# A change to a kernel

A Trainium2 kernel in raw Bass. Each change is traced through the code before it is run; then its result is given, and at the end why.

## The inputs

From the reference program:

~~~python
D_MODEL = 1024
BATCH = 1
SEQ = 256
DEPTH = 2
GRID_W = 64
CTX_LEN = 256
N_MOD = 9
D_FF = 2816
RMS_EPS = 1e-6
NEG_INF = -1e30
ROPE_THETA = 10000.0
N_MIX_GROUPS = 4
GROUP_W = D_MODEL // N_MIX_GROUPS
MIX_W = N_MIX_GROUPS * GROUP_W
MLA_HEADS = 4
MLA_NOPE = 64
MLA_ROPE = 32
MLA_V = GROUP_W // MLA_HEADS
MLA_Q_LORA = 256
MLA_KV_LORA = 128
MLA_QBLK = 128
NAT_HEADS = 4
NAT_HD = GROUP_W // NAT_HEADS
NAT_KR = 8
NAT_KC = 16
GDN_HEADS = 4
GDN_DK = 64
GDN_DV = GROUP_W // GDN_HEADS
GDN_CHUNK = 64
SSM_HEADS = 4
SSM_P = GROUP_W // SSM_HEADS
SSM_GROUPS = 2
SSM_STATE = 128
SSM_CHUNK = 128
CONV_K = 5
MLA_COLS = MLA_Q_LORA + MLA_KV_LORA + MLA_ROPE
NAT_COLS = 3 * GROUP_W
GDN_QK = GDN_HEADS * GDN_DK
GDN_QKV = 2 * GDN_QK + GDN_HEADS * GDN_DV
GDN_COLS = GDN_QKV + GROUP_W + 4 * GDN_HEADS
SSM_XBC = GROUP_W + 2 * SSM_GROUPS * SSM_STATE
SSM_COLS = GROUP_W + SSM_XBC + 2 * SSM_HEADS
IN_COLS = MLA_COLS + NAT_COLS + GDN_COLS + SSM_COLS
~~~

The reference program's inputs, by name, type and shape:

~~~text
x: float32 [1, 256, 1024]
c: float32 [1, 1024]
ctx: float32 [1, 256, 1024]
c_ctx: float32 [1024]
w_mod: float32 [2, 1024, 9216]
b_mod: float32 [2, 9216]
norm_g: float32 [2, 6, 1024]
ffn1_w1: float32 [2, 1024, 2816]
ffn1_w3: float32 [2, 1024, 2816]
ffn1_w2: float32 [2, 2816, 1024]
ffn2_w1: float32 [2, 1024, 2816]
ffn2_w3: float32 [2, 1024, 2816]
ffn2_w2: float32 [2, 2816, 1024]
w_in: float32 [2, 1024, 3256]
w_out: float32 [2, 1024, 1024]
mla_gq: float32 [2, 256]
mla_gkv: float32 [2, 128]
mla_wuq: float32 [2, 256, 384]
mla_wukv: float32 [2, 128, 512]
mla_gout: float32 [2, 256]
nat_rpb: float32 [2, 4, 15, 31]
nat_gout: float32 [2, 256]
gdn_conv_w: float32 [2, 5, 768]
gdn_a_log: float32 [2, 2, 4]
gdn_dt_bias: float32 [2, 2, 4]
gdn_gnorm: float32 [2, 64]
ssm_conv_w: float32 [2, 5, 768]
ssm_conv_b: float32 [2, 768]
ssm_a_log: float32 [2, 2, 4]
ssm_dt_bias: float32 [2, 2, 4]
ssm_d: float32 [2, 4]
ssm_gnorm: float32 [2, 256]
~~~

## The kernel

This version passes the check below. Parts that the changes do not touch are left out, as marked.

~~~python
from contextlib import ExitStack
import numpy as np
import concourse.bass as bass
from concourse import mybir
F32 = mybir.dt.float32
F32R = mybir.dt.float32r
ALU = mybir.AluOpType
ACT = mybir.ActivationFunctionType
AX = mybir.AxisListType.X
P = 128
RING = 4
SLOT = 8 * 272
EPS = 1e-6
NEG = -1e30
LEVELS = (5, 6)
C_IDENT, C_ONES, C_TRI, C_NEG, C_HALF, C_NATM = 0, 128, 256, 512, 768, 896
C_COS, C_SIN, C_ROT, C_PAIR, C_LEV = 960, 1216, 1472, 1504, 1536
C_FLIP = C_LEV + 2 * len(LEVELS) * P
C_DIR = C_FLIP + P
C_SEL = C_DIR + 2
C_TILE = C_SEL + 2
C_SPREAD = C_TILE + 4
C_END = C_SPREAD + 2 * P
def constants(grid_w, window, theta, rope, lat):
# ... lines 25 to 40 left out
    first = np.clip(q - window // 2, 0, grid_w - window)
# ... lines 42 to 66 left out
def trunk(nc, out, consts, x, c, ctx, c_ctx, w_mod, b_mod, norm_g, ffn1_w1, ffn1_w3, ffn1_w2,
# ... lines 68 to 70 left out
    LAYERS, D, _ = w_in.shape
    KC = D // P
    FF = ffn1_w1.shape[2]
    FB = FF // P
    LAT, CTX = x.shape[1], ctx.shape[1]
    T = LAT + CTX
    HALF = CTX
# ... lines 78 to 80 left out
    ROWS, RW = 4, 64
    NT = T // P
    MLA_SCALE, NAT_SCALE, GDN_SCALE = 96 ** -0.5, 64 ** -0.5, 64 ** -0.5
    PARTS = 2
    HB = FB // PARTS
    MOD_PIECES = NMOD * D // 256
    IN_PIECES = [[(1184, 256)], [(1440, 256)], [(1696, 256)], [(1952, 272)], [(2224, 256), (3248, 8)],
                 [(2480, 256)], [(2736, 256)], [(2992, 256)], [(0, 256)], [(256, 160)], [(416, 256)],
                 [(672, 256)], [(928, 256)]]
# ... lines 90 to 96 stand in the diff
    MOD_AFTER = {("up0", 0, 0): ("ffn0", 0), ("up1", 0, 0): ("ffn1", 0)}
    GAP_BEFORE = {("in", 0): ("gap0", 0), ("up0", 0, 1): ("gap1", 0), ("up0", 1, 0): ("gap2", 0),
                  ("in", 1): ("gap0", 1)}
    for l in range(LAYERS):
        stages += [((name, l, 0), count, True) for name, count in FFN_PIECES]
# ... lines 102 to 104 left out
    PIECES, SPLIT, SPLIT_PIECE = {}, [], []
# ... lines 106 to 110 left out
    for name, count, is_split in stages:
        for j in range(count):
# ... lines 113 to 115 left out
            if name in GAP_BEFORE and j == 0:
                for _ in range(MOD_PLAN[GAP_BEFORE[name]]):
                    next_piece(GAP_BEFORE[name], False)
# ... lines 119 to 125 stand in the diff
        if place is None or not 1 <= j <= MOD_PLAN[place]:
            return None
        return MOD_FIRST[place] + j - 1
    es = ExitStack()
    with es:
        ARENA = 30336
# ... lines 132 to 135 left out
        uT = sb("uT", [P, KC, T])
        cst_at = -(-nc.sbuf_base // 32) * 32
        cst = sb("cst", [P, C_END])
        ident_r = nc.alloc_sbuf_tensor_at("ident_r", [P, P], F32R, offset=cst_at + 4 * C_HALF)
        negmask_r = nc.alloc_sbuf_tensor_at("negmask_r", [P, 2, P], F32R, offset=cst_at + 4 * C_NEG)
        xT = sb("xT", [P, KC, T])
        ring = sb("ring", [P, RING, SLOT])
        prm = sb("prm", [P, LAYERS, 196])
        gpar = sb("gpar", [P, LAYERS, 36])
# ... lines 145 to 147 left out
        scT = sb("scT", [P, 2 * KC + 32])
# ... lines 149 to 155 left out
        ps = [es.enter_context(nc.psum_tensor(f"bank{b}", [P, 512], F32)) for b in range(8)]
        sems = {}
        def sem(name):
            if name not in sems:
                sems[name] = es.enter_context(nc.semaphore(name))
            return sems[name]
        ident = cst[:, C_IDENT:C_IDENT + P]
# ... lines 163 to 166 left out
        def view(at, *shape, parts=slice(0, P)):
            n = int(np.prod(shape))
            v = arena[parts, at:at + n]
            if len(shape) == 1:
                return v
            names = "abcd"[:len(shape)]
            return v.rearrange(f"p ({' '.join(names)}) -> p {' '.join(names)}",
                               **{k: s for k, s in zip(names, shape)})
        def rounded(name, at, *shape):
            return nc.alloc_sbuf_tensor_at(name, [P, *shape], F32R, offset=arena_at + 4 * at)
        uh, ul = rounded("uh", 0, KC, T), rounded("ul", 4096, KC, T)
        wh, wl = rounded("wh", 8192, 2, 2048), rounded("wl", 12288, 2, 2048)
        hh, hl = rounded("hh", 16384, HB, T), rounded("hl", 22016, HB, T)
        uTh, ul_in = rounded("uTh", ARENA, KC, T), rounded("ul_in", 15488, KC, T)
        wh_in, wl_in = rounded("wh_in", 19584, 2, SLOT), rounded("wl_in", 23936, 2, SLOT)
        sq = view(16384, KC, T)
        silu_t = view(27648, 2, T)
        sq_in, u_in = view(8192, KC, T), view(0, KC, T)
# ... lines 185 to 198 left out
        CIN = 4
# ... lines 200 to 233 left out
        tmp_s = view(27744, 2, 256)
        sc_s = uT[:, 4:6, :]
        xdt = uT[:, 6, :].rearrange("p (d n) -> p d n", d=2)
# ... lines 237 to 247 stand in the diff
        met = sem("met")
        def meeting(eng):
            count = [0]
            def meet():
                count[0] += 1
                eng.drain().then_inc(met, 1)
                eng.wait_ge(met, 4 * count[0])
            return meet
        def linked(eng, s):
            count = [0]
            def link(ins):
                count[0] += 1
                ins.then_inc(s, 1)
                eng.wait_ge(s, count[0])
# ... lines 262 to 269 left out
        row_copied, row_turned, mod_copied = sem("row_copied"), sem("row_turned"), sem("mod_copied")
        head_in = sem("head_in")
        cond_turned, cond_ready = sem("cond_turned"), sem("cond_ready")
        params_in, mla_w_in, nat_bias_in = sem("params_in"), sem("mla_w_in"), sem("nat_bias_in")
        setup_t, setup_copied = sem("setup_t"), sem("setup_copied")
        mod_ready = sem("mod_ready")
        x_ready, x_squared, x_scaled = sem("x_ready"), sem("x_squared"), sem("x_scaled")
        u_dve, u_act = sem("u_dve"), sem("u_act")
        sums_ready, rms_ready = sem("sums_ready"), sem("rms_ready")
# ... lines 279 to 283 left out
        UNITS = []
# ... lines 285 to 323 left out
        POST_BANK, PRE_BANK = 5, 4
# ... lines 325 to 330 left out
        def pre_halves(l, j):
            return halves(l, j == 2)
# ... lines 333 to 338 left out
        def wait_x(eng, q, m):
            if m in POOL_ADDS:
                eng.wait_ge(x_added, len(POOL_ADDS) * q + POOL_ADDS.index(m) + 1)
            else:
                eng.wait_ge(x_ready, (KC - len(POOL_ADDS)) * q + m + 1 - sum(a < m for a in POOL_ADDS))
# ... lines 344 to 355 left out
        def squares_of(j):
            return sq_in if j == 1 else sq
# ... lines 358 to 378 left out
        def _(sp):
            def piece(n, srcs):
                if n >= RING:
                    before = SPLIT[n - RING]
                    if before is None:
                        sp.wait_ge(mods_done, MOD_PIECE.index(n - RING) + 1)
                    else:
                        sp.wait_ge(wl_ready, before + 1)
                for dst, src in srcs:
                    sp.dma_start(dst, src).then_inc(weights_landed[n % RING], 16)
            def cols(n, k, w):
                return ring[:, n % RING, 0:k * w].rearrange("p (k w) -> p k w", k=k)
            def mod_piece(g):
                l, p = divmod(g, MOD_PIECES)
                n = MOD_PIECE[g]
                src = rows(w_mod[l])[:, :, p * 256:(p + 1) * 256]
                piece(n, [(cols(n, KC, 256)[:, h:h + 4, :], src[:, h:h + 4, :]) for h in (0, 4)])
            def mod_pieces(place, first=0, last=None):
                if place not in MOD_PLAN:
                    return
                for g in range(MOD_FIRST[place] + first, MOD_FIRST[place] + (last or MOD_PLAN[place])):
                    mod_piece(g)
            def up_srcs(w1, w3, part):
                def srcs(p, n):
                    dst = ring[:, n % RING, 0:2048].rearrange("p (w k n) -> p w k n", w=2, k=KC)
# ... lines 404 to 406 left out
            def down_srcs(w2, part):
                def srcs(p, n):
                    dst = cols(n, HB, P)
# ... lines 410 to 412 left out
            def ffn(l, f, w1, w3, w2):
                for part in range(PARTS):
                    up, down = up_srcs(rows(w1[l]), rows(w3[l]), part), down_srcs(rows(w2[l]), part)
                    for j, n in enumerate(PIECES[f"up{part}", l, f]):
                        piece(n, up(j, n))
                        if j == 0:
# ... lines 419 to 461 stand in the diff
                for j, ranges in enumerate(IN_PIECES):
                    n = PIECES["in", l][j]
                    dst = cols(n, KC, IN_WIDTH[j])
# ... lines 465 to 475 left out
                sp.dma_start(mlaw[:, 768:1280], mla_wukv[l]).then_inc(mla_w_in, 16)
                mod_pieces(("mix", l), last=RING)
                sp.wait_ge(pieces_done, SPLIT[PIECES["in", l][-1]] + 1)
                with nc.allow_non_contiguous_dma(reason="Toeplitz expansion of the window bias"):
                    for t in range(2):
                        for rq in range(2):
                            for h in range(NH):
                                at = ((l * NH + h) * 15 + 7 - (2 * t + rq)) * 31 + 15 - (RW - 1)
                                src = bass.AP(nat_rpb.tensor, at, [(1, RW), (31, ROWS), (1, RW)])
                                dst = natb[rq * RW:(rq + 1) * RW, t, h, :].rearrange("p (r k) -> p r k", r=ROWS)
                                sp.dma_start(dst, src).then_inc(nat_bias_in, 16)
                mod_pieces(("mix", l), first=RING)
                for j in range(OUT_PIECES):
                    n = PIECES["out", l][j]
                    dst = cols(n, KC, 256)
                    piece(n, [(dst[:, h:h + 4, :], wo[:, h:h + 4, j * 256:(j + 1) * 256]) for h in (0, 4)])
                ffn(l, 1, ffn2_w1, ffn2_w3, ffn2_w2)
            sp.wait_ge(sem("out_copied"), 4)
            sp.dma_start(out.rearrange("b (t p) n -> p (b t) n", p=P), view(0, 2, D)).then_inc(sem("stored"), 16)
            sp.wait_ge(sem("stored"), 16)
        @block.tensor
        def _(pe):
# ... lines 498 to 518 stand in the diff
                    turned = pe.matmul(bank[:, 256 + 2 * b:258 + 2 * b], mod_row[:, b * P:(b + 1) * P],
                                       cst[:, C_SEL:C_SEL + 2], start=True, stop=True)
# ... lines 521 to 532 stand in the diff
                def bank(g):
                    return ps[banks[(g - first) % len(banks)]]
                for g in range(first, last):
                    mod_product(g, bank(g), g if g == first else max(g - len(banks) + 1, first))
                    if g > first and len(banks) == 2:
                        mod_turn(g - 1, bank(g - 1))
                    if g == last - 1 or len(banks) == 1:
                        mod_turn(g, bank(g))
            def spread(n, bank, hs):
                pe.wait_ge(inverse_ready, n + 1)
                at = quadrants(hs)
                for i in tiles_of(hs):
                    last = pe.matmul(bank[:, i * P:(i + 1) * P],
                                     cst[at, C_TILE + i:C_TILE + i + 1].to_broadcast([P - at.start, P]),
                                     inverse[at, :], start=True, stop=True)
                last.then_inc(inverse_spread, 1)
            def token_sums(bank, squares, hs, first, last):
                for i in tiles_of(hs):
# ... lines 551 to 556 stand in the diff
                    pe.wait_ge(x_squared, 8 * (3 * l + j) + m + 1)
                    done = token_sums(ps[PRE_BANK], squares_of(j)[:, m, :], hs, m == 0, m == KC - 1)
                    if m == 2 and second[0] is not None:
                        mod_product(*second, second[0])
                    if m == 5 and second[0] is not None:
                        mod_turn(*second)
                done.then_inc(sums_ready, 1)
                if third[0] is not None:
                    mod_product(*third, third[0] - 1)
                spread(6 * l + 2 * j, ps[PRE_BANK], hs)
                if third[0] is not None:
                    mod_turn(*third)
            def postnorm(l, j, first):
# ... lines 570 to 576 left out
                token_sums(ps[POST_BANK], ysq_of(j), hs, False, True).then_inc(sums_ready, 1)
# ... lines 578 to 580 left out
            def gap(l, j):
                first, second, third = gap_mods(l, j)
# ... lines 583 to 590 left out
            def ffn(l, f, hs):
# ... lines 592 to 594 left out
                for part in range(PARTS):
                    g0 = FB * i + HB * part
                    for j, n in enumerate(PIECES[f"up{part}", l, f]):
                        b = SPLIT[n] % 2
                        pe.wait_ge(wl_ready, SPLIT[n] + 1)
# ... lines 600 to 603 left out
                        for g, k in order:
                            if fresh and g == 0:
                                wait_low(pe, l, 2 * f, k)
                            ws = slice((g * KC + k) * P, (g * KC + k + 1) * P)
                            last = split_product(ps[2 * (j % 2) + g][:, t0:T], (wh[:, b, ws], wl[:, b, ws]),
# ... lines 609 to 614 stand in the diff
                            mod_product(ffn_mod(l, f, part, j), ps[6], ffn_mod(l, f, part, j))
                    for j, n in enumerate(PIECES[f"down{part}", l, f]):
                        b = SPLIT[n] % 2
                        pe.wait_ge(wl_ready, SPLIT[n] + 1)
# ... lines 619 to 626 left out
            def proj(l):
                def product(n, k):
                    kind, j, c0, w, dest = UNITS[n]
# ... lines 630 to 641 left out
                pe.wait_ge(wl_ready, SPLIT[PIECES["in", l][0]] + 1)
# ... lines 643 to 649 left out
                for n in range(2, NU):
                    j = UNITS[n][1]
                    if j != UNITS[n - 1][1]:
                        pe.wait_ge(wl_ready, SPLIT[PIECES["in", l][j]] + 1)
# ... lines 654 to 926 left out
            def scan(l):
                for n in range(NT):
# ... lines 929 to 984 left out
                    pe.wait_ge(mod_copied, mods[1])
# ... lines 986 to 1024 left out
            def store():
                for m in range(KC):
                    wait_x(pe, 3 * LAYERS - 1, m)
                for t in range(2):
                    for i in range(2):
                        for m in range(4):
                            last = pe.transpose(ps[2 * t + i][:, m * P:(m + 1) * P],
                                                xT[:, 4 * i + m, CTX + t * P:CTX + (t + 1) * P], ident)
# ... lines 1033 to 1045 stand in the diff
                proj(l)
                meet()
                chunks(l)
# ... lines 1049 to 1058 left out
            store()
        @block.scalar
        def _(act):
# ... lines 1062 to 1080 stand in the diff
                    act.wait_ge(row_turned, g)
                A(mod_row[:, :], bank[:, 256:512], ACT.Copy).then_inc(row_copied, 1)
            def mod_column_out(g, bank):
                l, p = divmod(g, MOD_PIECES)
                act.wait_ge(row_turned, g + 1)
                A(modT[:, l, 2 * p:2 * p + 2, :], bank[:, 256:260].rearrange("p (b v) -> p b v", b=2),
                  ACT.Copy).then_inc(mod_copied, 1)
            def mod_work(first, last, banks=(6,)):
                def bank(g):
                    return ps[banks[(g - first) % len(banks)]]
                for g in range(first, last):
                    if g > first and len(banks) == 2:
                        mod_column_out(g - 1, bank(g - 1))
                    mod_row_out(g, bank(g))
                    if g == last - 1 or len(banks) == 1:
                        mod_column_out(g, bank(g))
            def round_piece(n, floats, high=wh):
                act.wait_ge(weights_landed[n % RING], 32 * (n // RING + 1))
                if SPLIT[n] >= 2:
                    act.wait_ge(pieces_done, SPLIT[n] - 1)
                A(high[:, SPLIT[n] % 2, 0:floats], ring[:, n % RING, 0:floats], ACT.Copy).then_inc(wh_ready, 1)
            def norm(n, bank, hs):
                act.wait_ge(sums_ready, n + 1)
                at = quadrants(hs)
                A(root[at, :], bank[at, 0:P], ACT.Sqrt, bias=epsc[at, 0:1], scale=1.0 / D).then_inc(rms_ready, 1)
# ... lines 1106 to 1114 left out
            def load_sqrt():
                A(small[:, 60:61], epsc[:, 0:1], ACT.Sqrt)
            def round_next(l, j):
# ... lines 1118 to 1120 left out
                if j2 == 1:
                    act.wait_ge(pieces_done, SPLIT[PIECES["down1", l, 0][-1]] + 1)
                    round_piece(PIECES["in", l2][0], KC * IN_WIDTH[0], wh_in)
                else:
                    round_piece(PIECES["up0", l2, j2 // 2][0], 2048)
            def prenorm(l, j, second=(None, None), third=(None, None)):
# ... lines 1127 to 1136 stand in the diff
                    if m == KC - 1 and second[0] is not None:
                        mod_column_out(*second)
# ... lines 1139 to 1144 stand in the diff
                        act.wait_ge(x_scaled, 8 * p + m + 1)
                        A(u[:, m, 0:CTX], u[:, m, 0:CTX], ACT.Identity, scale=gpre[:, j, m, 0:1],
                          bias=modT[:, l, 3 * j * KC + m, 0:1]).then_inc(u_act, 1)
                    act.wait_ge(u_dve, 8 * p + m + 1)
                    if 0 in hs:
                        act.wait_ge(u_act, 8 * p + m + 1)
                    A(high[:, m, t0:T], u[:, m, t0:T], ACT.Copy).then_inc(uh_ready, 1)
                    if m == 1 and third[0] is not None:
                        mod_column_out(*third)
            def gap(l, j):
                first, second, third = gap_mods(l, j)
# ... lines 1156 to 1165 left out
            def ffn(l, f, hs):
                t0 = HALF * hs[0]
                i = 2 * l + f
                for part in range(PARTS):
                    up, down = PIECES[f"up{part}", l, f], PIECES[f"down{part}", l, f]
                    g0 = FB * i + HB * part
                    for j in range(HB):
# ... lines 1173 to 1179 left out
                        act.wait_ge(gated, g0 + j + 1 + GATE_CREDIT)
                        A(hh[:, j, t0:T], silu_t[:, j % 2, t0:T], ACT.Copy).then_inc(hh_ready, 1)
                        if j and ffn_mod(l, f, part, j - 1) is not None:
# ... lines 1183 to 1188 stand in the diff
                        if j < KC - 1:
                            round_piece(down[j + 1], HB * P)
                        elif part + 1 < PARTS:
                            round_piece(PIECES[f"up{part + 1}", l, f][0], 2048)
# ... lines 1193 to 1196 left out
            def proj(l):
# ... lines 1198 to 1209 left out
                for n, (kind, j, c0, w, (to, b)) in enumerate(UNITS):
# ... lines 1211 to 1215 left out
                    if to == "cin":
# ... lines 1217 to 1219 left out
                        dst, src = cin[:, b % CIN, s0:2, 2:258], bank[:, :].rearrange("p (s n) -> p s n", s=2)[:, s0:2]
                    elif to == "krT":
                        dst, src = krT[64:96, :], bank[64:96, :]
                    elif to in ("cT", "nqkT"):
                        t0 = first_of(l, (to, b))
                        dst, src = {"cT": cT, "nqkT": nqkT}[to][:, b, t0:T], bank[:, t0:T]
                        scale = NAT_SCALE if to == "nqkT" and b < 2 else 1.0
                    else:
                        c1 = 256 if gates_only(l, (to, b)) else 0
                        dst = {"zgG": zgG, "zgS": zgS, "natv": natv}[to][:, b, c1:w]
                        src = bank[:, 0:w - c1]
                    A(dst, src, ACT.Copy, scale=scale).then_inc(proj_copied, 1)
# ... lines 1232 to 1382 left out
            def levels(l):
                def spread(dst, src, t):
                    for q in range(4):
                        o = slice(32 * q, 32 * q + 32)
                        at = src[o, :, :].rearrange("p x (d t h) -> p d t h x", d=2, t=NT)
                        last = A(dst.rearrange("p d (h n) -> p d h n", h=NH)[o, :, :, o], at[:, :, t], ACT.Copy)
                    return last
# ... lines 1390 to 1397 left out
                for t in range(NT):
                    w0 = (l * NT + t) * 2
                    for s in range(NLV):
                        c0 = w0 * NLV + 2 * s
                        for d in range(2):
                            act.wait_ge(sem("p1_ready"), c0 + d + 1)
                            A(P1[:, d, :], ps[2 + d][:, :], ACT.Copy).then_inc(sem("p1_copied"), 1)
# ... lines 1405 to 1429 left out
            def out_proj(l, hs):
                t0 = HALF * hs[0]
                for j in range(OUT_PIECES):
                    round_piece(PIECES["out", l][j], 2048)
                    if j == 0:
                        for m in range(KC):
                            A(uh[:, m, t0:T], uT[:, m, t0:T], ACT.Copy).then_inc(uh_ready, 1)
# ... lines 1437 to 1442 left out
            def store():
                for i in range(4):
                    act.wait_ge(sem("out_turned"), i + 1)
                    A(view(i * 512, 512), ps[i][:, :], ACT.Copy).then_inc(sem("out_copied"), 1)
            act.wait_ge(cond_turned, 1)
# ... lines 1448 to 1459 stand in the diff
                proj(l)
                meet()
                chunks(l)
# ... lines 1463 to 1473 left out
        def _(dve):
            meet = meeting(dve)
            link = linked(dve, sem("dve_link"))
            V = nc.vector
            TT, STT, TS = V.tensor_tensor, V.scalar_tensor_tensor, V.tensor_scalar
# ... lines 1479 to 1484 left out
            def setup():
                V.memset(epsc[:, 0:1], EPS)
                V.memset(epsc[:, 1:2], EPS * GDN_SCALE ** -2).then_inc(sem("const_set"), 1)
                for n in range(GATE_CREDIT):
                    V.memset(small[:, 52 + n:53 + n], 0.0).then_inc(gated, 1)
                    V.memset(small[:, 54 + n:55 + n], 0.0).then_inc(hl_ready, 1)
                for n in range(Y_CREDIT):
# ... lines 1492 to 1507 stand in the diff
                dve.wait_ge(mod_copied, MOD_PIECES * l + 12 * j + 8)
                both = modT[:, l, 3 * j * KC:(3 * j + 2) * KC, :]
                link(TT(both, both, wide(prm[:, l, 3 * j * KC:(3 * j + 2) * KC], 2), ALU.add))
                g = wide(prm[:, l, 72 + 2 * j * KC:72 + (2 * j + 1) * KC], 2)
                link(STT(gpre[:, j], part(l, 3 * j + 1), 1.0, g, ALU.add, ALU.mult))
                V.memset(small[:, 58:59], 0.0).then_inc(mod_ready, 1)
            def post_gains(l, j):
                dve.wait_ge(mod_copied, MOD_PIECES * l + 12 * j + 12)
# ... lines 1516 to 1519 left out
            def norm(n, hs):
                dve.wait_ge(rms_ready, n + 1)
                at = quadrants(hs)
                V.reciprocal(inverse[at, :], root[at, :]).then_inc(inverse_ready, 1)
            def split_in(l, j):
# ... lines 1525 to 1535 stand in the diff
                        if p:
                            wait_x(dve, p - 1, m)
                        TT(u[:, m, t0:T], xT[:, m, t0:T], ps[PRE_BANK][:, t0:T], ALU.mult).then_inc(x_scaled, 1)
                        dve.wait_ge(x_scaled, 8 * p + m + 1)
                        TS(u[:, m, CTX:T], u[:, m, CTX:T], gpre[:, j, m, 1:2],
                           modT[:, l, 3 * j * KC + m, 1:2], ALU.mult, ALU.add).then_inc(u_dve, 1)
                    if m % 2 == 1:
                        b = m - 1
                        dve.wait_ge(uh_ready, split_before(l, j) + b + 1)
                        TT(low[:, b, t0:T], u[:, b, t0:T], high[:, b, t0:T].bitcast(F32), ALU.subtract
                           ).then_inc(ul_ready, 1)
            def y_block(q, j, m, y1, y, t0):
# ... lines 1548 to 1550 left out
                dst = yacc if m == 0 else ysq_of(j)
                TT(dst[:, t0:T], y, y, ALU.mult).then_inc(y_sq, 1)
# ... lines 1553 to 1555 left out
            def postnorm(l, j, hs):
# ... lines 1557 to 1560 left out
                for m in range(KC + 1):
                    if m < KC:
                        y = uT[:, m, t0:T]
                        dve.wait_ge(y_gained, KC * q + m + 1)
                        TT(y, y, ps[POST_BANK][:, t0:T], ALU.mult).then_inc(y_scaled, 1)
                    if m and m - 1 not in POOL_ADDS:
                        dve.wait_ge(y_scaled, KC * q + m)
                        x = xT[:, m - 1, t0:T]
                        TT(x, x, uT[:, m - 1, t0:T], ALU.add).then_inc(x_ready, 1)
            def ffn(l, f, hs):
# ... lines 1571 to 1573 left out
                for part in range(PARTS):
                    up, down = PIECES[f"up{part}", l, f], PIECES[f"down{part}", l, f]
                    g0 = FB * i + HB * part
                    for j in range(HB):
                        if j < HB - 1:
                            split_rest(up[j + 1], 2048)
                        else:
                            split_rest(down[0], HB * P)
                        dve.wait_ge(pieces_done, SPLIT[up[j]] + 1)
                        dve.wait_ge(silu_done, g0 + j + 1)
                        ht = silu_t[:, j % 2, t0:T]
# ... lines 1585 to 1590 stand in the diff
                        if j < KC - 1:
                            split_rest(down[j + 1], HB * P)
                        elif part + 1 < PARTS:
                            split_rest(PIECES[f"up{part + 1}", l, f][0], 2048)
                        dve.wait_ge(pieces_done, SPLIT[down[j]] + 1)
                        y = uT[:, j, t0:T]
                        bank = ps[Y_BANKS[j % 2]][:, t0:T]
                        if part == 0:
                            V.tensor_copy(y, bank).then_inc(y_copied, 1)
# ... lines 1600 to 1604 left out
            def conv(l):
                dve.wait_ge(pads_zero, l + 1)
                for j in range(len(IN_PIECES)):
                    if j + 1 < len(IN_PIECES):
                        split_in(l, j + 1)
                    for b in [unit[4][1] for unit in UNITS if unit[1] == j and unit[4][0] == "cin"]:
                        dve.wait_ge(proj_copied, NU * l + CIN_UNIT[b] + 1)
                        s0 = first_of(l, ("cin", b)) // CTX
                        src = cin[:, b % CIN, s0:2, :]
                        dst = convT[:, b, :].rearrange("p (s n) -> p s n", s=2)[:, s0:2]
# ... lines 1615 to 1941 left out
            def add_out(n, ts, out_tm, from_state, within, tmp, egc, done):
                for d in range(2):
                    o = slice(d * 256, d * 256 + 256)
                    first = n % 2 == 0
                    dst = out_tm[:, ts[d], :]
# ... lines 1947 to 1955 left out
                last.then_inc(done, 1)
            def out_proj(l, hs):
# ... lines 1958 to 1965 left out
                for m in range(KC):
                    if m % 2 == 0 and m // 2 + 1 < OUT_PIECES:
                        split_rest(PIECES["out", l][m // 2 + 1], 2048)
                    dve.wait_ge(y_mixed, 8 * l + m + 1)
                    y = uT[:, m, t0:T]
                    V.tensor_copy(y, ps[Y_BANKS[m % 2]][:, t0:T]).then_inc(y_copied, 1)
# ... lines 1972 to 1981 stand in the diff
                meet()
                chunks(l)
                attention(l)
# ... lines 1985 to 1992 left out
        def _(pool):
            meet = meeting(pool)
# ... lines 1995 to 2001 left out
            def split_first(n, floats, parts=(wh, wl)):
                pool.wait_ge(wh_ready, SPLIT[n] + 1)
                pool.wait_ge(wl_ready, SPLIT[n])
                high, low = parts
                b = SPLIT[n] % 2
                G.tensor_tensor(low[:, b, 0:floats], ring[:, n % RING, 0:floats],
                                high[:, b, 0:floats].bitcast(F32), ALU.subtract).then_inc(wl_ready, 1)
            def postnorm(l, j, hs):
                t0 = HALF * hs[0]
                for m in POOL_ADDS:
                    pool.wait_ge(y_scaled, KC * (3 * l + j) + m + 1)
                    x = xT[:, m, t0:T]
                    G.tensor_tensor(x, x, uT[:, m, t0:T], ALU.add).then_inc(x_added, 1)
            def low_rest(l, j, t0, u, high, low):
                for m in range(1, KC, 2):
                    pool.wait_ge(uh_ready, split_before(l, j) + m + 1)
                    G.tensor_tensor(low[:, m, t0:T], u[:, m, t0:T], high[:, m, t0:T].bitcast(F32), ALU.subtract
                                    ).then_inc(ul_pool, 1)
# ... lines 2020 to 2028 stand in the diff
                split_first(PIECES["in", l][0], KC * IN_WIDTH[0], (wh_in, wl_in))
                postnorm(l, 0, post_halves(l, 0))
                prenorm(l, 1)
# ... lines 2032 to 2103 left out
    consts = constants(grid_w=64, window=16, theta=10000.0, rope=32, lat=inputs['x'].shape[1])
# ... lines 2105 to 2110 left out
~~~

## The check

Each version is built for the chip and then run in the instruction-level simulator with its race detector on. The run must end, and the outputs must be finite and agree with the reference within bounds. A version can fail by a data race, a semaphore race, a deadlock, NaN or inf, wrong values, a read of memory that it has not written, or a refusal by the build. The simulator fills memory that was never written with NaN and refuses most reads of bytes that still belong to an earlier tile.

## Change 1, to the kernel above

~~~diff
--- before.py
+++ after.py
@@ -90,7 +90,7 @@
     IN_WIDTH = [sum(w for _, w in ranges) for ranges in IN_PIECES]
     OUT_PIECES = D // 256
     FFN_PIECES = [(f"{way}{part}", count) for part in range(PARTS) for way, count in (("up", HB), ("down", KC))]
-    MOD_PLAN = {("start", 0): 8, ("ffn0", 0): 9, ("ffn1", 0): 3, ("gap0", 0): 3, ("mix", 0): 27, ("gap1", 0): 3,
+    MOD_PLAN = {("start", 0): RING, ("spare", 0): 4, ("ffn0", 0): 9, ("ffn1", 0): 3, ("gap0", 0): 3, ("mix", 0): 27, ("gap1", 0): 3,
                 ("gap2", 0): 3, ("gap0", 1): 3, ("mix", 1): 13}
     assert sum(MOD_PLAN.values()) == LAYERS * MOD_PIECES
     stages = [(("start", 0), MOD_PLAN["start", 0], False)]
@@ -119,7 +119,7 @@
     MOD_FIRST, MOD_PIECE = {}, []
     for place, count in MOD_PLAN.items():
         MOD_FIRST[place] = len(MOD_PIECE)
-        MOD_PIECE += PIECES[place]
+        MOD_PIECE += PIECES.get(place, [None] * count)
     FIRST_PIECES = [PIECES[name][0] for name in PIECES if name[0] in ("up0", "in")]
     def ffn_mod(l, f, part, j):
         place = MOD_AFTER.get((f"up{part}", l, f))
@@ -237,11 +237,13 @@
         xdc = uT[:, 7, :].rearrange("p (d n) -> p d n", d=2)
         fin_sq = view(20576, 2, NT, 256)
         xin = view(0, NT, D)
-        prow = view(4096, LAYERS, 2, P)
-        crow = view(4608, P)
+        prow = view(29184, LAYERS, 2, P)
+        crow = view(29696, P)
+        spare = view(8192, 4, 2048)
         uTf = uT[:, :, :].rearrange("p k t -> p (k t)")
-        HEAD_DMAS, PARAM_DMAS = 4, 1 + NT + LAYERS * 17
-        START_EARLY = 8
+        HEAD_DMAS, MOD_PARAM_DMAS, PARAM_DMAS = 4, LAYERS * 2, 2 + LAYERS * 15
+        START_MODS = MOD_PLAN["start", 0] + MOD_PLAN["spare", 0]
+        SETUP_AFTER = 9
         def rows(w):
             return w.rearrange("(k p) n -> p k n", p=P)
         weights_landed = [sem(f"weights_landed{s}") for s in range(RING)]
@@ -419,43 +421,54 @@
                             mod_pieces(GAP_BEFORE.get((f"up{part}", l, f)))
                         if ffn_mod(l, f, part, j) is not None:
                             mod_piece(ffn_mod(l, f, part, j))
+                        if (l, f, part, j) == (0, 0, 0, 4):
+                            params()
                     for j, n in enumerate(PIECES[f"down{part}", l, f]):
                         piece(n, down(j, n))
-            sp.dma_start(cst[:, 0:C_LEV], consts[:, 0:C_LEV]).then_inc(head_in, 16)
-            sp.dma_start(cst[:, C_FLIP:C_END], consts[:, C_FLIP:C_END]).then_inc(head_in, 16)
+            sp.dma_start(cst[:, 0:C_TRI], consts[:, 0:C_TRI]).then_inc(head_in, 16)
+            sp.dma_start(cst[:, C_DIR:C_END], consts[:, C_DIR:C_END]).then_inc(head_in, 16)
             sp.dma_start(crow[0:8, :], c_ctx.rearrange("(k p) -> k p", p=P)).then_inc(head_in, 16)
             sp.dma_start(crow[8:16, :], c[0].rearrange("(k p) -> k p", p=P)).then_inc(head_in, 16)
-            mod_pieces(("start", 0), last=RING)
             for t in range(NT):
                 src = (ctx if t < 2 else x)[0, (t % 2) * P:(t % 2 + 1) * P, :]
-                sp.dma_start(xin[:, t, :], src).then_inc(params_in, 16)
-            dmas = NT
+                sp.dma_start(xin[:, t, :], src).then_inc(sem("x_in"), 16)
+            mod_pieces(("start", 0))
             for l in range(LAYERS):
-                a, b = prow[:, l, 0, :], prow[:, l, 1, :]
-                rows_of = [(a[0:72], b_mod[l].rearrange("(m p) -> m p", p=P)),
-                           (a[72:120], norm_g[l].rearrange("j (m p) -> (j m) p", p=P)),
-                           (b[0:30], gdn_conv_w[l].rearrange("k (m p) -> (k m) p", p=P)),
-                           (b[30:60], ssm_conv_w[l].rearrange("k (m p) -> (k m) p", p=P)),
-                           (b[60:66], ssm_conv_b[l].rearrange("(m p) -> m p", p=P)),
-                           (b[66:68], mla_gq[l].rearrange("(m p) -> m p", p=P)),
-                           (b[68:69], mla_gkv[l].rearrange("(m p) -> m p", p=P)),
-                           (b[69:71], mla_gout[l].rearrange("(m p) -> m p", p=P)),
-                           (b[71:73], nat_gout[l].rearrange("(m p) -> m p", p=P)),
-                           (b[73:75], ssm_gnorm[l].rearrange("(m p) -> m p", p=P)),
-                           (b[75:76, 0:64], gdn_gnorm[l].rearrange("(m p) -> m p", p=64)),
-                           (b[75:76, 64:128], gdn_gnorm[l].rearrange("(m p) -> m p", p=64))]
-                for at, gp, sp_ in ((0, gdn_dt_bias, ssm_dt_bias), (16, gdn_a_log, ssm_a_log)):
-                    for kind, par in enumerate((gp, sp_)):
-                        dst = gpar[:, l, at:at + 16].rearrange("p (d k h) -> p d k h", d=2, k=2)[:, :, kind, :]
-                        rows_of.append((dst, par[l].partition_broadcast(P)))
-                rows_of.append((gpar[:, l, 32:36], ssm_d[l].partition_broadcast(P)))
-                for dst, src in rows_of:
-                    sp.dma_start(dst, src).then_inc(params_in, 16)
-                dmas += len(rows_of)
-            sp.dma_start(cst[:, C_LEV:C_FLIP], consts[:, C_LEV:C_FLIP]).then_inc(params_in, 16)
-            dmas += 1
-            assert dmas == PARAM_DMAS
-            mod_pieces(("start", 0), first=RING)
+                a = prow[:, l, 0, :]
+                for dst, src in ((a[0:72], b_mod[l].rearrange("(m p) -> m p", p=P)),
+                                 (a[72:120], norm_g[l].rearrange("j (m p) -> (j m) p", p=P))):
+                    sp.dma_start(dst, src).then_inc(sem("mod_params_in"), 16)
+            for i in range(MOD_PLAN["spare", 0]):
+                g = MOD_FIRST["spare", 0] + i
+                src = rows(w_mod[0])[:, :, g * 256:(g + 1) * 256]
+                dst = spare[:, i, :].rearrange("p (k w) -> p k w", k=KC)
+                for h in (0, 4):
+                    sp.dma_start(dst[:, h:h + 4, :], src[:, h:h + 4, :]).then_inc(sem(f"spare_landed{i}"), 16)
+            def params():
+                dmas = 2
+                sp.dma_start(cst[:, C_TRI:C_LEV], consts[:, C_TRI:C_LEV]).then_inc(params_in, 16)
+                sp.dma_start(cst[:, C_LEV:C_DIR], consts[:, C_LEV:C_DIR]).then_inc(params_in, 16)
+                for l in range(LAYERS):
+                    b = prow[:, l, 1, :]
+                    rows_of = [(b[0:30], gdn_conv_w[l].rearrange("k (m p) -> (k m) p", p=P)),
+                               (b[30:60], ssm_conv_w[l].rearrange("k (m p) -> (k m) p", p=P)),
+                               (b[60:66], ssm_conv_b[l].rearrange("(m p) -> m p", p=P)),
+                               (b[66:68], mla_gq[l].rearrange("(m p) -> m p", p=P)),
+                               (b[68:69], mla_gkv[l].rearrange("(m p) -> m p", p=P)),
+                               (b[69:71], mla_gout[l].rearrange("(m p) -> m p", p=P)),
+                               (b[71:73], nat_gout[l].rearrange("(m p) -> m p", p=P)),
+                               (b[73:75], ssm_gnorm[l].rearrange("(m p) -> m p", p=P)),
+                               (b[75:76, 0:64], gdn_gnorm[l].rearrange("(m p) -> m p", p=64)),
+                               (b[75:76, 64:128], gdn_gnorm[l].rearrange("(m p) -> m p", p=64))]
+                    for at, gp, sp_ in ((0, gdn_dt_bias, ssm_dt_bias), (16, gdn_a_log, ssm_a_log)):
+                        for kind, par in enumerate((gp, sp_)):
+                            dst = gpar[:, l, at:at + 16].rearrange("p (d k h) -> p d k h", d=2, k=2)[:, :, kind, :]
+                            rows_of.append((dst, par[l].partition_broadcast(P)))
+                    rows_of.append((gpar[:, l, 32:36], ssm_d[l].partition_broadcast(P)))
+                    for dst, src in rows_of:
+                        sp.dma_start(dst, src).then_inc(params_in, 16)
+                    dmas += len(rows_of)
+                assert dmas == PARAM_DMAS
             for l in range(LAYERS):
                 ffn(l, 0, ffn1_w1, ffn1_w3, ffn1_w2)
                 wi, wo = rows(w_in[l]), rows(w_out[l])
@@ -498,21 +511,21 @@
             meet = meeting(pe)
             def landed(n):
                 pe.wait_ge(weights_landed[n % RING], 32 * (n // RING + 1))
-            def setup():
-                pe.wait_ge(params_in, 16 * PARAM_DMAS)
-                pe.wait_ge(mod_copied, START_EARLY)
-                for l in range(LAYERS):
-                    for r, (at, n) in enumerate(((0, 120), (120, 76))):
-                        last = pe.transpose(ps[0][:, l * 196 + at:l * 196 + at + n], prow[0:n, l, r, :],
-                                            ident[0:n, 0:n])
-                last.then_inc(setup_t, 1)
+            def setup_x():
+                pe.wait_ge(sem("x_in"), 16 * NT)
                 for m in range(KC):
-                    if m == 6:
-                        pe.wait_ge(setup_copied, 1)
+                    if m >= 6:
+                        pe.wait_ge(sem("x_copied"), m - 5)
                     for t in range(NT):
-                        last = pe.transpose(ps[(2 + m) % 8][:, t * P:(t + 1) * P],
+                        last = pe.transpose(ps[2 + m % 6][:, t * P:(t + 1) * P],
                                             xin[:, t, m * P:(m + 1) * P], ident)
                     last.then_inc(setup_t, 1)
+            def setup_params(r, bank):
+                width = (120, 76)[r]
+                for l in range(LAYERS):
+                    last = pe.transpose(bank[:, l * width:(l + 1) * width], prow[0:width, l, r, :],
+                                        ident[0:width, 0:width])
+                last.then_inc(sem("params_turned"), 1)
             def mod_turn(g, bank):
                 pe.wait_ge(row_copied, g + 1)
                 for b in range(2):
@@ -521,12 +534,18 @@
                 turned.then_inc(row_turned, 1)
             def mod_product(g, bank, bank_free):
                 n = MOD_PIECE[g]
-                landed(n)
+                if n is None:
+                    i = g - MOD_FIRST["spare", 0]
+                    pe.wait_ge(sem(f"spare_landed{i}"), 32)
+                    weights = spare[:, i, :]
+                else:
+                    landed(n)
+                    weights = ring[:, n % RING, :]
                 if bank_free:
                     pe.wait_ge(mod_copied, bank_free)
                 for k in range(KC):
                     at = slice(32 * (k % 4), 32 * (k % 4) + 32)
-                    product = pe.matmul(bank[at, 256:512], scT[:, 2 * k:2 * k + 32], ring[:, n % RING, k * 256:(k + 1) * 256],
+                    product = pe.matmul(bank[at, 256:512], scT[:, 2 * k:2 * k + 32], weights[:, k * 256:(k + 1) * 256],
                                         start=k < 4, stop=k >= 4)
                 product.then_inc(mods_done, 1)
             def mod_work(first, last, banks=(6,)):
@@ -551,6 +570,11 @@
                     done = pe.matmul(bank[32 * i:32 * i + 32, 0:P], ones[:, 0:32], squares[:, i * P:(i + 1) * P],
                                      start=first, stop=last)
                 return done
+            def start_sums():
+                for m in range(KC):
+                    pe.wait_ge(x_squared, m + 1)
+                    done = token_sums(ps[PRE_BANK], squares_of(0)[:, m, :], (0, 1), m == 0, m == KC - 1)
+                done.then_inc(sums_ready, 1)
             def prenorm(l, j, second=(None, None), third=(None, None)):
                 hs = pre_halves(l, j)
                 for m in range(KC):
@@ -609,6 +633,9 @@
                                                  (uh[:, k, t0:T], ul[:, k, t0:T]), k == 0, k == KC - 1)
                             if k == KC - 1:
                                 last.then_inc((w1_done, pieces_done)[g], 1)
+                        if (l, f, part, j) == (0, 0, 0, SETUP_AFTER):
+                            pe.wait_ge(params_in, 16 * PARAM_DMAS)
+                            setup_params(1, ps[POST_BANK])
                         if j and ffn_mod(l, f, part, j - 1) is not None:
                             mod_turn(ffn_mod(l, f, part, j - 1), ps[6])
                         if ffn_mod(l, f, part, j) is not None:
@@ -1033,13 +1060,16 @@
                         last.then_inc(sem("out_turned"), 1)
             pe.wait_ge(head_in, 16 * HEAD_DMAS)
             pe.transpose(ps[1][:, 0:16], crow[0:16, :], ident[0:16, 0:16]).then_inc(cond_turned, 1)
+            setup_x()
             pe.wait_ge(cond_ready, 1)
-            mod_work(0, START_EARLY, banks=(6, 0))
-            setup()
-            meet()
-            mod_work(START_EARLY, MOD_PLAN["start", 0], banks=(6, 0))
-            prenorm(0, 0)
-            pe.wait_ge(mod_copied, MOD_PLAN["start", 0])
+            mod_work(0, 4, banks=(0, 1))
+            pe.wait_ge(sem("mod_params_in"), 16 * MOD_PARAM_DMAS)
+            setup_params(0, ps[2])
+            start_sums()
+            mod_work(4, 6, banks=(0, 1))
+            spread(0, ps[PRE_BANK], (0, 1))
+            mod_work(6, START_MODS, banks=(0, 1))
+            pe.wait_ge(mod_copied, START_MODS)
             for l in range(LAYERS):
                 ffn(l, 0, pre_halves(l, 0))
                 gap(l, 0)
@@ -1062,19 +1092,18 @@
             meet = meeting(act)
             link = linked(act, sem("act_link"))
             A = nc.scalar.activation
-            def setup():
+            def setup_mod_params():
+                act.wait_ge(sem("params_turned"), 1)
+                A(prm[:, :, 0:120], ps[2][:, 0:LAYERS * 120].rearrange("p (l n) -> p l n", l=LAYERS), ACT.Copy
+                  ).then_inc(sem("mod_params_set"), 1)
+            def setup_params():
+                act.wait_ge(sem("params_turned"), 2)
+                A(prm[:, :, 120:196], ps[POST_BANK][:, 0:LAYERS * 76].rearrange("p (l n) -> p l n", l=LAYERS), ACT.Copy
+                  ).then_inc(sem("params_set"), 1)
                 act.wait_ge(params_in, 16 * PARAM_DMAS)
-                act.wait_ge(sem("const_set"), 1)
-                act.wait_ge(setup_t, 1)
-                A(prm[:, :, :].rearrange("p l n -> p (l n)"), ps[0][:, 0:LAYERS * 196], ACT.Copy
-                  ).then_inc(setup_copied, 1)
-                for m in range(KC):
-                    act.wait_ge(setup_t, 2 + m)
-                    A(xT[:, m, :], ps[(2 + m) % 8][:, :], ACT.Copy).then_inc(setup_copied, 1)
                 A(ident_r[:, :], ident, ACT.Copy)
                 A(negmask_r[:, :, :], cst[:, C_NEG:C_NEG + 2 * P].rearrange("p (d n) -> p d n", d=2), ACT.Copy)
-                for l in range(LAYERS):
-                    link(A(gpar[:, l, 16:32], gpar[:, l, 16:32], ACT.Exp))
+                A(gpar[:, :, 16:32], gpar[:, :, 16:32], ACT.Exp).then_inc(sem("gpar_exp"), 1)
             def mod_row_out(g, bank):
                 act.wait_ge(mods_done, g + 1)
                 if g:
@@ -1127,10 +1156,8 @@
                 hs = pre_halves(l, j)
                 t0 = HALF * hs[0]
                 p = 3 * l + j
-                u, high = (u_in, uTh) if j == 1 else (uT, uh)
                 for m in range(KC):
-                    if p:
-                        wait_x(act, p - 1, m)
+                    wait_x(act, p - 1, m)
                     A(squares_of(j)[:, m, t0:T], xT[:, m, t0:T], ACT.Square).then_inc(x_squared, 1)
                     if m == 4 and second[0] is not None:
                         mod_row_out(*second)
@@ -1139,6 +1166,12 @@
                 norm(6 * l + 2 * j, ps[PRE_BANK], hs)
                 if third[0] is not None:
                     mod_row_out(*third)
+                prenorm_blocks(l, j, third)
+            def prenorm_blocks(l, j, third=(None, None)):
+                hs = pre_halves(l, j)
+                t0 = HALF * hs[0]
+                p = 3 * l + j
+                u, high = (u_in, uTh) if j == 1 else (uT, uh)
                 act.wait_ge(mod_ready, p + 1)
                 for m in range(KC):
                     if 0 in hs:
@@ -1183,6 +1216,8 @@
                             mod_column_out(ffn_mod(l, f, part, j - 1), ps[6])
                         if ffn_mod(l, f, part, j) is not None:
                             mod_row_out(ffn_mod(l, f, part, j), ps[6])
+                        if (l, f, part, j) == (0, 0, 0, SETUP_AFTER):
+                            setup_params()
                     if part == PARTS - 1:
                         load_sqrt()
                     for j in range(KC):
@@ -1448,12 +1483,15 @@
             act.wait_ge(sem("sc_zero"), 1)
             A(scT[:, 0:2 * KC].rearrange("p (k v) -> p v k", v=2), ps[1][:, 0:16].rearrange("p (v k) -> p v k", v=2),
               ACT.Silu).then_inc(cond_ready, 1)
-            mod_work(0, START_EARLY, banks=(6, 0))
-            setup()
-            meet()
-            mod_work(START_EARLY, MOD_PLAN["start", 0], banks=(6, 0))
+            act.wait_ge(sem("const_set"), 1)
+            load_sqrt()
+            mod_work(0, 4, banks=(0, 1))
+            setup_mod_params()
+            norm(0, ps[PRE_BANK], (0, 1))
+            mod_work(4, 6, banks=(0, 1))
+            mod_work(6, START_MODS, banks=(0, 1))
             round_piece(PIECES["up0", 0, 0][0], 2048)
-            prenorm(0, 0)
+            prenorm_blocks(0, 0)
             for l in range(LAYERS):
                 ffn(l, 0, pre_halves(l, 0))
                 gap(l, 0)
@@ -1492,16 +1530,24 @@
                     V.memset(small[:, 56 + n:57 + n], 0.0).then_inc(y_copied, 1)
             def split_rest(n, floats, parts=(wh, wl)):
                 dve.wait_ge(wh_ready, SPLIT[n] + 1)
-                if SPLIT[n] and SPLIT_PIECE[SPLIT[n] - 1] in FIRST_PIECES:
+                if SPLIT[n] > 1 and SPLIT_PIECE[SPLIT[n] - 1] in FIRST_PIECES:
                     dve.wait_ge(wl_ready, SPLIT[n])
                 at = ring[:, n % RING, 0:floats]
                 high, low = parts
                 b = SPLIT[n] % 2
                 TT(low[:, b, 0:floats], at, high[:, b, 0:floats].bitcast(F32), ALU.subtract
                    ).then_inc(wl_ready, 1)
+            def setup_x():
+                for m in range(KC + 1):
+                    if m < KC:
+                        dve.wait_ge(setup_t, m + 1)
+                        V.tensor_copy(xT[:, m, :], ps[2 + m % 6][:, :]).then_inc(sem("x_copied"), 1)
+                    if m:
+                        dve.wait_ge(sem("x_copied"), m)
+                        TT(sq[:, m - 1, :], xT[:, m - 1, :], xT[:, m - 1, :], ALU.mult).then_inc(x_squared, 1)
             def neg_a():
-                for l in range(LAYERS):
-                    link(TS(gpar[:, l, 16:32], gpar[:, l, 16:32], -1.0, None, ALU.mult))
+                dve.wait_ge(sem("gpar_exp"), 1)
+                TS(gpar[:, :, 16:32], gpar[:, :, 16:32], -1.0, None, ALU.mult).then_inc(sem("gpar_set"), 1)
             def part(l, i):
                 return modT[:, l, i * KC:(i + 1) * KC, :]
             def pre_gains(l, j):
@@ -1525,11 +1571,15 @@
                 split_rest(PIECES["in", l][j], KC * IN_WIDTH[j], (wh_in, wl_in))
             def prenorm(l, j):
                 hs = pre_halves(l, j)
+                n = 6 * l + 2 * j
+                pre_gains(l, j)
+                norm(n, hs)
+                prenorm_blocks(l, j)
+            def prenorm_blocks(l, j):
+                hs = pre_halves(l, j)
                 t0 = HALF * hs[0]
                 p, n = 3 * l + j, 6 * l + 2 * j
                 u, high, low = (u_in, uTh, ul_in) if j == 1 else (uT, uh, ul)
-                pre_gains(l, j)
-                norm(n, hs)
                 dve.wait_ge(inverse_spread, n + 1)
                 for m in range(KC + 1):
                     if m < KC:
@@ -1585,6 +1635,8 @@
                         TT(ht, ht, ps[2 * (j % 2) + 1][:, t0:T], ALU.mult).then_inc(gated, 1)
                         dve.wait_ge(hh_ready, g0 + j + 1)
                         TT(hl[:, j, t0:T], ht, hh[:, j, t0:T].bitcast(F32), ALU.subtract).then_inc(hl_ready, 1)
+                        if (l, f, part, j) == (0, 0, 0, SETUP_AFTER):
+                            neg_a()
                     if part == PARTS - 1:
                         post_gains(l, 2 * f)
                     for j in range(KC):
@@ -1972,10 +2024,15 @@
                     y_block(q, 1, m, y_before(l, 1) + m + 1, y, t0)
                 postnorm(l, 1, hs)
             setup()
-            meet()
-            neg_a()
+            setup_x()
+            norm(0, (0, 1))
+            dve.wait_ge(sem("mod_params_set"), 1)
+            pre_gains(0, 0)
+            split_rest(PIECES["up0", 0, 0][0], 2048)
+            prenorm_blocks(0, 0)
             for l in range(LAYERS):
-                prenorm(l, 0)
+                if l:
+                    prenorm(l, 0)
                 ffn(l, 0, pre_halves(l, 0))
                 prenorm(l, 1)
                 conv(l)
@@ -2020,9 +2077,9 @@
             def prenorm(l, j):
                 low_rest(l, j, HALF * pre_halves(l, j)[0], *((u_in, uTh, ul_in) if j == 1 else (uT, uh, ul)))
             G.memset(scT[:, :], 0.0).then_inc(sem("sc_zero"), 1)
-            meet()
             for l in range(LAYERS):
-                split_first(PIECES["up0", l, 0][0], 2048)
+                if l:
+                    split_first(PIECES["up0", l, 0][0], 2048)
                 if l:
                     postnorm(l - 1, 2, post_halves(l - 1, 2))
                 prenorm(l, 0)
~~~

### Trace

1. Hunks in order.
 - `MOD_PLAN`: "start" 8 becomes RING=4, with a new "spare" of 4; `MOD_PIECE` takes None for spares.
 - Views: `prow` at 29184, `crow` at 29696, `spare` at 8192 (4×2048 floats).
 - SP: head DMAs narrowed, `x_in`, `mod_params_in`, `spare_landed{i}`, and `params()` moved into ffn at j=4.
 - PE: `setup_x` on banks 2–7, `setup_params(r, bank)`, `mod_product` from ring or spare, `start_sums`, a hook at j=9 on bank 5, and a new start order.
 - ACT: `setup_mod_params`, `setup_params`, `prenorm` split in two, start on banks 0 and 1.
 - DVE: `split_rest` guard, `setup_x` with squares, `neg_a` at j=9, new start order.
 - Pool: the first `meet()` and the first `split_first` are gone.

2. Piece counts. The plan sums to 4+4+9+3+3+27+3+3+3+13 = 72, and LAYERS*MOD_PIECES = 2*36 = 72. `MOD_FIRST["spare", 0]` is 4, so g=4..7 have n=None. For ring piece n=4, SP waits `MOD_PIECE.index(0)+1` = 1; for n=7 it waits 4. PE raises `mods_done` in g order, so these match.

3. Arena bytes. `spare` spans floats 8192..16384, which is exactly `wh` (8192..12288) plus `wl` (12288..16384). Could rounding overwrite a spare too early? ACT reaches `round_piece(PIECES["up0", 0, 0][0], 2048)` only after the column copy of g=7, which waits `row_turned` 8, behind every spare product. `wl` is written after `wh_ready`, which is later still. `xin` is 0..4096, under `uh`, whose first write is after the norm. `sq` is 16384..20480, under `hh`, and is read before ffn. `prow` and `crow` end at 29824, inside ARENA 30336 and above `silu_t`, which ends at 28672. Other users of that tail are in omitted lines.

4. Constants. The head loads ident and ones (0..256) and C_DIR..C_END, which holds SEL, TILE and SPREAD. The early readers printed are `ident`, `ones`, C_SEL and C_TILE, all covered. `ident_r` and `negmask_r` are written after ACT waits `params_in`. PARAM_DMAS = 2+2*15: ten b rows, four gpar rows and ssm_d make 15 per layer, so the assertion holds.

5. Does `mod_work(0, 4, banks=(0, 1))` lose bank protection? Bank 1 held the condition transpose; `pe.wait_ge(cond_ready, 1)` follows ACT's read. g=2 waits `mod_copied` 1 and g=3 waits 2. `mod_work(4, 6)` starts with bank_free 4, and g=5 also waits 4; `mod_work(6, 8)` waits 6. Each reuse follows the column copy.

6. PE `setup_x` by hand: m=0..5 write banks 2..7. m=6 waits `x_copied` 1 and writes bank 2; m=7 waits 2 and writes bank 3. DVE copies m=0..7 in order, so each reuse is covered. On leaving the loop PE has seen `x_copied` at 2 only. The DVE reads of m=2..7 (banks 4, 5, 6, 7, 2, 3) may still be pending as far as PE knows.

7. What next touches those banks? PE runs mod work on banks 0 and 1, then `pe.wait_ge(sem("mod_params_in"), 16 * MOD_PARAM_DMAS)`, then `setup_params(0, ps[2])`, which writes `bank[:, 0:240]` of bank 2. DVE's `V.tensor_copy(xT[:, m, :], ps[2 + m % 6][:, :])` at m=6 reads that bank and signals `x_copied` 7. Does another wait carry this order?
 - `landed(n)` and `mod_params_in` come from SP DMAs, and SP has no printed wait before them (pieces 0..3 are below RING).
 - `row_copied` and `mod_copied` come from ACT. ACT's start waits are `cond_turned`, `sc_zero`, `const_set`, `mods_done` and `row_turned`. Of these only `const_set` is DVE's, and DVE raises it in `setup()`, before any x copy.
 No chain leads from DVE's copy of m=6 to the PE transpose. The removed code ordered its setup bank with `mod_copied` and `setup_copied`; nothing replaces that here.

8. Second place: `start_sums` writes `ps[PRE_BANK]`, bank 4, after `pe.wait_ge(x_squared, m + 1)`. For m=0 that is `x_squared` 1. DVE's order is copy 0, copy 1, square 0, copy 2, square 1. Square 0 thus precedes copy 2, and copy 2 reads bank 4. The first `token_sums` matmul can write bank 4 while copy 2 is still to run; PE's own latest copy wait is 2, and copy 2 signals 3. This is a write against an unordered read too.

9. Is it harmful or merely untidy? The engines run their own streams and meet only at semaphores, and the Trainium skill's PSUM page says a TensorE write and a VectorE read of one bank and quadrant at once collide without arbitration. If PE got there first, xT block 6 would hold parameters. Timing favours DVE, since PE waits for large weight loads first, so values may well come out right; yet no wait establishes the order.

10. Deadlock at the start? PE needs DVE's squares for `start_sums`; DVE's `setup_x` needs only `setup_t` and its own counts. ACT's `norm(0)` waits `sums_ready` 1, then serves g=4, 5. `spread` waits `inverse_ready`, from DVE after `rms_ready`. DVE's `pre_gains` waits `mod_copied` 8, and PE and ACT get there without further DVE signals. No cycle.

11. `split_rest` guard: SPLIT 1 skips its wait because DVE itself now splits piece 0, so `wl_ready` increments stay in one stream. Pool's next split waits `wl_ready`. One `meet()` left each of four engines, so the counts still agree. At j=9 bank 5 carries only the second transposes: PE waits `params_in`, ACT waits `params_turned` 2, and DVE waits `gpar_exp`. SP issued `params()` at j=4, so that hook does not block.

12. Forecast. The allocation, the piece numbering and the start order hold. Bank 2 at `setup_params(0, ps[2])` and bank 4 at the first `start_sums` product are overwritten by PE with no wait on the DVE copies of x blocks 6 and 2. A detector that follows semaphores should report a data race at the start, bank 2 first in PE order. The remaining doubt is that the DMA time keeps the accesses apart in a timed run.

Verdict before the run: it fails with a data race (chance of passing: 13 in 100).

### Result

The version failed with a data race.

~~~text
PsumBankConflict: PSUM bank conflict (core 0): PE WRITE(bank2) and the earlier DVE READ(bank2) both use PSUM bank 2, partitions 0-31, and nothing orders them: the earlier instruction is DVE instruction #20 and engine PE is only synchronized with DVE instructions through #10.
Prior Instruction I-16050 : DVE TensorCopy wait:S[setup_t]>=7 out=[dt.float32@xT_set+3072:[[4096, 128], [1, 512]]] in=[dt.float32@bank2_set:[[512, 128], [1, 512]]]  update:S[x_copied]++1
Current Instruction I-1006 :  PE Matmult wait:S[mod_params_in]>=64 out=[dt.float32@bank2_set:[[512, 128], [1, 120]]] in=[dt.float32@cst_set:[[2440, 120], [1, 120]], dt.float32@arena_set+29184:[[30336, 120], [1, 128]]] start_tensor_calc=True stop_tensor_calc=True is_transpose=True tile_size=(128, 128) tile_position=(0, 0) 
~~~

## Trying a fix

Step 7 found this fault: PE I-1006 is `setup_params(0, ps[2])`, and DVE I-16050, instruction #20, is the block 6 copy, whereas PE knows DVE only through #10. PE needs `x_copied` at `KC` before this write, which also covers bank 4 of step 8.

~~~diff
--- before.py
+++ after.py
@@ -1065,4 +1065,5 @@
             mod_work(0, 4, banks=(0, 1))
             pe.wait_ge(sem("mod_params_in"), 16 * MOD_PARAM_DMAS)
+            pe.wait_ge(sem("x_copied"), KC)
             setup_params(0, ps[2])
             start_sums()
~~~

`x_copied` reaches 8 after the last DVE read of banks 2 to 7, and `start_sums` follows the new wait, so both reuses are ordered. No cycle arises: DVE's copies need only `setup_t`, whose eight increments PE has already issued. The remaining risk is a second fault in left-out lines, such as another user of the arena tail or of bank 5, that the early stop hid. Chance of passing: 84 in 100.

The patched version passed the check.

The run confirms that waiting for `x_copied` at `KC` clears the reported pair and that no cycle results; the patched version was not run on a chip. The patch cures the fault. Bank 2 needs only `x_copied` 7 and bank 4 only 3, so block 7's copy is ordered too, although neither of these two reuses needs it. Bank 4's share was never tested alone.

## Why change 1 failed

The deciding rule is in the message and in the Trainium skill's PSUM page: nothing orders two engines on one bank and quadrant but a wait, direct or through other engines, and the hardware does not arbitrate. A later writer of a bank and quadrant needs a wait, direct or through other engines, that rests on the last read there by each other engine.

Before the change, the `meet()` after `setup()` protected later writes to those banks.

On a chip the skill's collision, with mostly wrong read data, is possible; whether timing would hide it is not run.

The trace in hindsight. The forecast was right, and by the right cause. Steps 6 and 7 decided it: PE's wait count at the end of `setup_x`, and the missing chain to the copy of block 6.

Step 9, "xT block 6 would hold parameters", is too wide in extent: two transposes of 120 columns cover 240 of that block's 512. Its "Timing favours DVE" is a guess for a chip, not run there.

Step 8's bank 4 hazard stands in the code but was not reported, since the check stopped at bank 2; the patched version's one wait orders it as well. Step 3 left later users of the arena's tail to omitted lines, and the passing run reported no fault there. The first result settles step 12's doubt for the checker: it goes by waits, not by timing.

To carry over. When a change drops a wait or a barrier such as `meet()`, or reuses PSUM banks in a new order, compare, for each bank's next writer, the highest reader count that writer has waited for, directly or through other engines, with the count of the bank's last read.
